# A change to a kernel

A Trainium2 kernel in Tile. Each change is traced through the code before it is run; then its result is given, and at the end why.

## The inputs

From the reference program:

~~~python
D_MODEL = 2048
BATCH = 1
SEQ = 1024
DEPTH = 1
PLE_DIM = 256
D_MIX = D_MODEL
D_GLA = D_MIX // 2
D_SB = D_MIX - D_GLA
GLA_HEADS = 4
GLA_DK = (D_GLA // 2) // GLA_HEADS
GLA_DV = D_GLA // GLA_HEADS
GLA_GATE_RANK = 16
GLA_TAU = 16.0
GLA_CHUNK = 64
SB_HEADS = 8
SB_DH = D_SB // SB_HEADS
SB_BLOCK = 128
EPS = 1e-6
GLA_QK = GLA_HEADS * GLA_DK
SPLITS = [GLA_QK, GLA_QK, D_GLA, D_GLA, GLA_GATE_RANK, D_SB, D_SB, D_SB, D_SB]
D_IN = sum(SPLITS)
kernel_name = "hybrid_gla_stickbreaking_parallel_heads"
_drawn_inputs = setup_inputs
def setup_inputs(seed: int = 0) -> dict:
    key = jax.random.key(seed)
    ks = jax.random.split(key, 12)
    f32 = jnp.float32
    x = jax.random.normal(ks[0], (BATCH, SEQ, D_MODEL), f32)
    p = jax.random.normal(ks[1], (DEPTH, BATCH, SEQ, PLE_DIM), f32)
    g_pre = 1.0 + 0.02 * jax.random.normal(ks[2], (DEPTH, D_MODEL), f32)
    w_in = jax.random.normal(ks[3], (DEPTH, D_MODEL, D_IN), f32) * D_MODEL ** -0.5
    w_a2 = jax.random.normal(ks[4], (DEPTH, GLA_GATE_RANK, GLA_QK), f32) * GLA_GATE_RANK ** -0.5
    b_a = 0.1 * jax.random.normal(ks[5], (DEPTH, GLA_QK), f32)
    g_gla_head = 1.0 + 0.02 * jax.random.normal(ks[6], (DEPTH, GLA_DV), f32)
    w_out = jax.random.normal(ks[7], (DEPTH, D_MIX, D_MODEL), f32) * D_MIX ** -0.5
    g_post = 1.0 + 0.02 * jax.random.normal(ks[8], (DEPTH, D_MODEL), f32)
    w_ple_gate = jax.random.normal(ks[9], (DEPTH, D_MODEL, D_MODEL), f32) * D_MODEL ** -0.5
    b_ple_gate = 0.02 * jax.random.normal(ks[10], (DEPTH, D_MODEL), f32)
    w_ple_proj = jax.random.normal(ks[11], (DEPTH, PLE_DIM, D_MODEL), f32) * PLE_DIM ** -0.5
    return {"x": x, "p": p, "g_pre": g_pre, "w_in": w_in, "w_a2": w_a2, "b_a": b_a,
            "g_gla_head": g_gla_head, "w_out": w_out, "g_post": g_post,
            "w_ple_gate": w_ple_gate, "b_ple_gate": b_ple_gate, "w_ple_proj": w_ple_proj}
def setup_inputs(seed=0):
    import zlib
    import numpy as np
    out = dict(_drawn_inputs(seed))
    spreads = {}
    factors = {}
    for name, (base, spread) in spreads.items():
        noise = np.random.default_rng([zlib.crc32(name.encode()), seed]).standard_normal(out[name].shape)
        drawn = base * np.exp(spread * noise) if base else spread * noise
        out[name] = __import__('jax').numpy.asarray(drawn.astype(out[name].dtype))
    for name, factor in factors.items():
        out[name] = (out[name] * factor).astype(out[name].dtype)
    return out
~~~

## The kernel

This version passes the check below. Parts that the changes do not touch are left out, as marked.

~~~python
from collections import deque
import functools
import heapq
import itertools
import numpy as np
import concourse.bass as bass
from concourse import mybir
from concourse._compat import with_exitstack
F32 = mybir.dt.float32
F32R = mybir.dt.float32r
U8 = mybir.dt.uint8
U16 = mybir.dt.uint16
AF = mybir.ActivationFunctionType
ALU = mybir.AluOpType
P = 128
D = 2048
T = 1024
HT = 512
KT = D // P
HALVES = (0, 1)
GLA_HEADS = 4
SB_HEADS = 8
DK = 128
TAU = 16.0
EPS = 1e-6
PLE = 256
LEVELS = (64, 32, 16, 8, 4, 2, 1)
OFF_GQ, OFF_GK, OFF_GV, OFF_GG, OFF_LR = 0, 512, 1024, 2048, 3072
OFF_SQ, OFF_SK, OFF_SV, OFF_SG = 3088, 4112, 5136, 6160
def unit_offsets():
    offs = []
    for h in range(GLA_HEADS):
        offs += [OFF_GK + P * h, OFF_GQ + P * h, OFF_GV + 2 * P * h, OFF_GV + 2 * P * h + P]
    for h in range(SB_HEADS):
        offs += [OFF_SK + P * h, OFF_SQ + P * h, OFF_SV + P * h]
    return offs
RATE_GLA = 1.0
W0, W1, W2 = 3, 6, 1
RATE_SB = 0.9
W3 = 10
V_MID, V_END, VW = ("X", "X"), ("E", "E"), 3
L1, L2, PERIOD = 8, 8, 5
W = 2 * HT
KP = KT // 2
LAG = 10
RATE_BG = 0.5
RATE_TAIL = 1.1
LAST_11 = 4
PACE_QKV, PACE_TAIL = 15, 4
@with_exitstack
def layer(ctx, tc, xT, w_in, w_gate, w_lr, w_a2, b_a, g_pre, g_head, w_out, g_post,
          w_g, b_g, w_p, pT, ident, masks, sel_in, out):
    nc = tc.nc
    V, A, G, PE = nc.vector, nc.scalar, nc.gpsimd, nc.tensor
    dma = nc.sync.dma_start
    dma2 = nc.sync.dma_start
    const = ctx.enter_context(tc.tile_pool(name="const", bufs=1))
    def gap(pool, n):
        pool.tile([P, n // 4], F32, name=f"gap{len(gaps)}")
        gaps.append(n)
    gaps = []
    gap(const, 128)
    act = ctx.enter_context(tc.tile_pool(name="act", bufs=1))
    top = ctx.enter_context(tc.tile_pool(name="top", bufs=1, side="right"))
    gap(top, 224)
    w_open = tc.tile_pool(name="w", bufs=4, side="right")
    wpool = w_open.__enter__()
    dram = ctx.enter_context(tc.tile_pool(name="dram", bufs=1, space=bass.MemoryType.DRAM))
    psum = ctx.enter_context(tc.tile_pool(name="psum", bufs=1, space=bass.MemoryType.PSUM))
    serial = [0]
    def nm(base):
        serial[0] += 1
        return f"{base}_{serial[0]}"
    def ps(tag):
        bufs = {"dn": 4, "z": 2, "t": 1, "o": 1}[tag]
        return psum.tile([P, HT], F32, tag=tag, name=nm(tag), bufs=bufs)
    def load_const(ap, dt=F32):
        t = const.tile(list(ap.shape), dt, name=nm("c"))
        dma(t, ap)
        return t
    def mm(o, lhsT, rhs, start, stop):
        PE.matmul(o, lhsT, rhs, start=start, stop=stop)
    def f(t):
        return t.bitcast(F32)
    A.preload_act_table_set("natural_log_exp_and_others")
    gpre_s = load_const(g_pre)
    gap(const, 192)
    ones_r = const.tile([P, P], F32R, name="ones_r")
    def split(hi, lo, src, eng=None):
        A.activation(hi, src, AF.Copy)
        (eng or V).tensor_tensor(lo, src, f(hi), op=ALU.subtract)
    def raw_tile():
        return wpool.tile([P, HT], F32, tag="raw", name=nm("raw"), bufs=2)
    new_raw = [raw_tile]
    turn_raw = [0]
    lo_eng = [V]
    def wload(src):
        n = src.shape[-1]
        with tc.high_priority(offset=700):
            raw = new_raw[turn_raw[0] % len(new_raw)]()
            turn_raw[0] += 1
            hi = wpool.tile([P, HT], F32R, tag="hi", name=nm("hi"))
            lo = wpool.tile([P, HT], F32R, tag="lo", name=nm("lo"))
            dma(raw[:, :n], src)
            split(hi[:, :n], lo[:, :n], raw[:, :n], lo_eng[turn_raw[0] % len(lo_eng)])
        return hi, lo
    def act_wide(hf, kp):
        return (act.tile([P, W], F32R, tag=f"h{hf}_{kp}", name=nm("ah")),
                act.tile([P, W], F32R, tag=f"l{hf}_{kp}", name=nm("al")))
    def part(t, k):
        return t[:, (k % 2) * HT:(k % 2 + 1) * HT]
    def parts(pairs):
        return [tuple(part(t, i) for t in pair) for pair in pairs for i in range(2)]
    def dense(wsrc, acts, halves, evac):
        out_ps = {hf: ps("dn") for hf in halves}
        for q in range(KT // 4):
            hi, lo = wload(wsrc[q])
            for kk in range(4):
                k = 4 * q + kk
                sl = slice(kk * P, (kk + 1) * P)
                for hf in halves:
                    ah, al = acts[hf][k]
                    mm(out_ps[hf], hi[:, sl], ah, k == 0, False)
                    mm(out_ps[hf], lo[:, sl], ah, False, False)
                    mm(out_ps[hf], hi[:, sl], al, False, k == KT - 1)
                if k < KT - 1:
                    step()
        for hf in halves:
            with tc.high_priority(offset=300):
                evac(hf, out_ps[hf])
        step()
    urgent, jobs, beside = deque(), deque(), deque()
    rate = [0.0, 0.0]
    pace = [0, PACE_QKV]
    def advance(queue):
        while queue:
            if next(queue[0], None) is not None:
                return True
            queue.popleft()
        return False
    def step():
        advance(urgent)
        pace[0] += 1
        if pace[0] % pace[1] == 0:
            advance(beside)
        rate[0] += rate[1]
        while rate[0] >= 1.0:
            rate[0] -= 1.0
            advance(jobs)
    def column_sums(z, src, hi, lo):
        split(hi, lo, src)
        mm(z, ones_r, hi, True, False)
        mm(z, ones_r, lo, False, True)
    def rsqrt_mean(acc, n, dst, new):
        z = ps("z")
        column_sums(z, acc, new(F32R), new(F32R))
        a, y, t = new(), new(), new()
        V.tensor_scalar(a, z, 1.0 / n, EPS, op0=ALU.mult, op1=ALU.add)
        A.activation(y, a, AF.Ln)
        A.activation(y, y, AF.Exp, scale=-0.5)
        V.tensor_tensor(t, y, y, op=ALU.mult)
        V.tensor_tensor(t, t, a, op=ALU.mult)
        V.tensor_scalar(t, t, -0.5, 1.5, op0=ALU.mult, op1=ALU.add)
        V.tensor_tensor(dst, y, t, op=ALU.mult)
    def new_rstd(hf):
        return const.tile([P, HT], F32, tag=f"rstd{hf}", name=nm("rstd"))
    rstd = {}
    def U(n):
        return [w_in[n, q] for q in range(4)]
    x_act = {hf: [None] * KT for hf in HALVES}
    pair = {}
    acc = {}
    lr_ps = {0: ps("t"), 1: ps("o")}
    first = [{hf: ps("dn") for hf in HALVES} for _ in range(2)]
    with tc.tile_pool(name="start", bufs=1) as sp:
        ones = sp.tile([P, P], F32, name="ones")
        V.memset(ones, 1.0)
        V.tensor_copy(ones_r, ones)
        warm = ps("z")
        for _ in range(14):
            mm(warm[:, :P], ones, ones, True, True)
        lr_raw = sp.tile([P, KT, 16], F32, name="lr_raw")
        lr_w = sp.tile([P, KT, 32], F32, name="lr_w")
        dma(lr_raw, w_lr)
        G.memset(lr_w, 0.0)
        V.tensor_tensor(lr_w[:, :, :16], lr_raw,
                        gpre_s.rearrange("p (k o) -> p k o", o=1).to_broadcast([P, KT, 16]), op=ALU.mult)
        raws = {hf: [] for hf in HALVES}
        squares_left = deque()
        def square(hf, k, raw):
            if k == 0:
                acc[hf] = sp.tile([P, HT], F32, name=f"acc{hf}")
                A.activation(acc[hf], raw, AF.Square)
                return
            sq = sp.tile([P, HT], F32, tag=f"sq{hf}", name=nm("sq"), bufs=2)
            A.activation(sq, raw, AF.Square)
            (V if hf == 0 else G).tensor_tensor(acc[hf], sq, acc[hf], op=ALU.add)
        for q in range(4):
            w = [wload(w_in[n, q]) for n in range(2)]
            for kk in range(4):
                k = 4 * q + kk
                sl = slice(kk * P, (kk + 1) * P)
                for hf in HALVES:
                    raw = sp.tile([P, HT], F32, tag="xraw", name=nm("xraw"), bufs=20)
                    dma(raw, part(xT[hf, k // 2], k))
                    raws[hf].append(raw)
                    if k % 2 == 0:
                        pair[hf] = act_wide(hf, k // 2)
                    ah, al = (part(t, k) for t in pair[hf])
                    x_act[hf][k] = (ah, al)
                    A.activation(ah, raw, AF.Copy, scale=gpre_s[:, k:k + 1])
                    V.scalar_tensor_tensor(al, raw, gpre_s[:, k:k + 1], f(ah), op0=ALU.mult,
                                           op1=ALU.subtract)
                    squares_left.append((hf, k, raw))
                    if len(squares_left) > LAG:
                        square(*squares_left.popleft())
                    for n in range(2):
                        mm(first[n][hf], w[n][0][:, sl], ah, k == 0, False)
                        mm(first[n][hf], w[n][1][:, sl], ah, False, False)
                        mm(first[n][hf], w[n][0][:, sl], al, False, k == KT - 1)
                    if kk == 3:
                        for g in range(4):
                            PE.matmul(lr_ps[hf][32 * g:32 * g + 32], lr_w[:, 4 * q + g], raws[hf][4 * q + g],
                                      start=q == 0, stop=q == 3, tile_position=(0, 32 * g))
        idn, gpost_s, bg_s, ba_s, ghead_s = (load_const(a) for a in (ident, g_post, b_g, b_a, g_head))
        gap(const, 64)
        while squares_left:
            square(*squares_left.popleft())
        with tc.high_priority(offset=300):
            for hf in HALVES:
                rstd[hf] = new_rstd(hf)
                rsqrt_mean(acc[hf], D, rstd[hf],
                           lambda dt=F32: sp.tile([P, HT], dt, tag="rs", name=nm("rs"), bufs=5))
    o_d = [[dram.tile([P, W], F32, name=f"o_d{kp}_{hf}") for kp in range(KP)] for hf in HALVES]
    og_d = [[dram.tile([P, W], F32, name=f"og_d{n}_{hf}") for n in range(KP)] for hf in HALVES]
    keep = ctx.enter_context(tc.tile_pool(name="keep", bufs=1, reuse_waits="tile"))
    with tc.tile_pool(name="att", bufs=1, reuse_waits="tile") as ap:
        BUFS = {"u": 12, "E": 2, "X": 2, "s": 2, "q": 1, "v": 1, "b": 1, "st": 2, "o": 1, "eb": 4}
        GLA_BUFS = {"a2": 1, "a2h": 1, "a2c": 1, "lr": 1, "kt": 1, "o2": 1, "mask": 1}
        SB_BUFS = {"E2": 2, "s2": 2}
        own = [tc.tile_pool(name="gla", bufs=1, reuse_waits="tile")]
        own.append(own[0].__enter__())
        def to_sb():
            own[0].__exit__(None, None, None)
            own[0] = tc.tile_pool(name="sb", bufs=1, reuse_waits="tile")
            own[1] = own[0].__enter__()
        def at(tag, shape=(P, HT), dt=F32):
            pool, bufs = (ap, BUFS[tag]) if tag in BUFS else (own[1], {**GLA_BUFS, **SB_BUFS}[tag])
            return pool.tile(list(shape), dt, tag=tag, name=nm(tag), bufs=bufs)
        eb_gap = []
        lrT = at("lr", dt=F32R)
        mask_s = at("mask", (P, P + 640), U8)[:, :P + 512]
        sel = at("E")
        dma(sel[:, :P + 2], sel_in)
        sel_r = at("X", (P, P), F32R)
        V.tensor_copy(sel_r, sel[:, :P])
        pick = const.tile([P, 2], F32, name="pick")
        gap(const, 224)
        V.tensor_copy(pick, sel[:, P:P + 2])
        mask_f = at("E")
        dma(mask_f, masks)
        V.tensor_copy(mask_s[:, P:], mask_f)
        V.tensor_copy(mask_s[:, :P], idn)
        def evac_plain(dst, scale=None):
            def go(hf, p):
                dst[hf] = at("u")
                if scale is None:
                    V.tensor_tensor(dst[hf], p, rstd[hf], op=ALU.mult)
                else:
                    V.scalar_tensor_tensor(dst[hf], p, scale, rstd[hf], op0=ALU.mult, op1=ALU.mult)
            return go
        def evac_turned(dst, parts):
            def go(hf, p):
                vt = at("v")
                V.tensor_tensor(vt, p, rstd[hf], op=ALU.mult)
                if parts == 1:
                    dst[hf] = at("u")
                else:
                    dst[hf] = (at("u", dt=F32R), at("u", dt=F32R))
                urgent.append(turn(vt, dst[hf], parts))
            return go
        def turn_by_dma(src, n, mid, tag):
            pl = at(mid, (P, 2 * n), U16)
            A.activation(pl.rearrange("p (two n) -> p two n", two=2),
                         src.bitcast(U16)[:, :2 * n].rearrange("p (n two) -> p two n", two=2), AF.Copy)
            tt = at(tag, (P, 2 * n), U16)
            nc.sync.dma_start(tt.rearrange("p (c t) -> p c t", t=P), pl, transpose=True)
            return tt.rearrange("p (two c t) -> p two c t", two=2, t=P)
        def turn(vt, dst, parts):
            w = turn_by_dma(vt, HT, V_MID[parts - 1], V_END[parts - 1])
            for _ in range(VW):
                yield 1
            full = dst if parts == 1 else at("o")
            V.tensor_copy(full.bitcast(U16).rearrange("p (c t two) -> p two c t", c=4, two=2), w)
            if parts == 2:
                split(*dst, full)
            yield 1
        def ch(t, c):
            return t[:, c * P:(c + 1) * P]
        def gla(h, kp, qp, vp):
            while urgent:
                yield 1
            a2, a2h, a2c = at("a2", (P, P)), at("a2h", (P, P), F32R), at("a2c", (P, P), F32R)
            dma2(a2, w_a2[:, h * P:(h + 1) * P])
            split(a2h, a2, a2)
            V.tensor_scalar(a2, a2, pick[:, 1:2], None, op0=ALU.mult)
            V.scalar_tensor_tensor(a2c, f(a2h), pick[:, 0:1], a2, op0=ALU.mult, op1=ALU.add)
            S = None
            for hf in HALVES:
                rows = slice(64 * hf, 64 * hf + 64)
                k, q = kp[hf], qp[hf]
                lg = ps("z")
                mm(lg, a2c[rows], lrT[rows], True, True)
                bias = ba_s[:, h:h + 1]
                b = at("b")
                V.tensor_scalar(b, lg, bias, 0.0, op0=ALU.add, op1=ALU.min)
                e = at("E")
                A.activation(e, lg, AF.Abs, bias=bias)
                A.activation(e, e, AF.Exp, scale=-1.0)
                A.activation(e, e, AF.Ln, bias=1.0)
                V.tensor_tensor(b, b, e, op=ALU.subtract)
                for c in range(4):
                    V.tensor_tensor_scan(ch(b, c), ch(b, c), ch(b, c), initial=0.0,
                                         op0=ALU.add, op1=ALU.bypass)
                sc = at("s")
                G.memset(sc, 0.0)
                qe = at("q")
                A.activation(qe, b, AF.Exp, scale=1.0 / TAU)
                b3 = b.rearrange("p (c t) -> p c t", c=4)
                if not eb_gap:
                    eb_gap.append(gap(ap, 128))
                eb = at("eb", (P, 4))
                V.tensor_copy(eb, qe[:, P - 1::P])
# ... lines 334 to 341 left out
                def cut(t, hl):
                    r = t.rearrange("p (n two h) -> p n two h", two=2, h=hl)
                    return r[:, :, 0, :], r[:, :, 1, :]
                def factors(hl):
                    n = HT // (2 * hl)
                    b_lo, b_hi = cut(b, hl)
                    ref = b_lo[:, :, hl - 1:hl].to_broadcast([P, n, hl])
# ... lines 349 to 358 left out
                def upper(t, hl):
                    r = t.rearrange("p (c n two h) -> p c n two h", c=4, two=2, h=hl)
                    return r[:, :, :, 1, :]
                def mask(i, hl):
                    n = 64 // hl
                    m = mask_s[:, P + i * 64:P + (i + 1) * 64].rearrange("p (o n h) -> p o n h", o=1, h=hl)
                    return m.to_broadcast([P, 4, n, hl])
                def level(li, x):
                    hl = LEVELS[li]
                    z = ps("z")
                    n = P - hl
                    for c in range(4):
                        mm(z[:n, c * 64:(c + 1) * 64].rearrange("p (n h) -> p n h", h=hl), ch(x, c)[:, :n],
                           cut(ch(x, c), hl)[1], True, True)
                    V.copy_predicated(upper(sc[:n], hl), mask(li, hl)[:n],
                                      z[:n, :256].rearrange("p (c n h) -> p c n h", c=4, h=hl))
                def sums(src):
                    n = src.shape[-1]
                    hi, lo = at("X", dt=F32R), at("E", dt=F32R)
                    split(hi[:, :n], lo[:, :n], src)
                    return hi[:, :n], lo[:, :n]
                def add_up(hi, lo):
                    n = hi.shape[-1]
                    z = ps("z")
                    mm(z[:, :n], ones_r, hi, True, False)
                    mm(z[:, :n], ones_r, lo, False, True)
                    return z
                def prep_diag():
                    e = at("E")
                    V.tensor_tensor(e, k, q, op=ALU.mult)
                    return sums(e)
                def put_diag(x):
                    c4 = "p (c t) -> p c t"
                    V.copy_predicated(sc.rearrange(c4, c=4),
                                      mask_s[:, :P].rearrange(c4, c=1).to_broadcast([P, 4, P]),
                                      add_up(*x).rearrange(c4, c=4))
                def prep_one():
                    e = at("E", (P, 256))
                    b_lo, b_hi = (v[:, :, 0] for v in cut(b, 1))
                    V.tensor_tensor(e, b_hi, b_lo, op=ALU.subtract)
                    A.activation(e, e, AF.Exp, scale=1.0 / TAU)
                    V.tensor_tensor(e, e, cut(k, 1)[0][:, :, 0], op=ALU.mult)
                    V.tensor_tensor(e, e, cut(q, 1)[1][:, :, 0], op=ALU.mult)
                    return sums(e)
                def put_one(x):
                    z = add_up(*x)[:, :256].rearrange("p (c n h) -> p c n h", c=4, h=1)
                    V.copy_predicated(upper(sc, 1), mask(6, 1), z)
                def prep_two():
                    x_lo, x_hi = cut(factors(2), 2)
                    e = at("E")
                    e3 = e.rearrange("p (s n h) -> p s n h", s=2, h=2)
                    V.tensor_tensor(e3[:, 0], x_lo, x_hi, op=ALU.mult)
                    V.tensor_tensor(e3[:, 1], x_lo[:, :, ::-1], x_hi, op=ALU.mult)
                    return sums(e)
                def put_two(x):
                    z = add_up(*x).rearrange("p (s c n h) -> p s c n h", s=2, c=4, h=2)
                    V.copy_predicated(upper(sc, 2), mask(5, 2), z[:, 0])
                    V.copy_predicated(upper(sc, 2), mask(7, 2), z[:, 1])
# ... lines 417 to 428 left out
                for i in range(len(terms)):
                    if i + 1 < len(terms):
                        xs.append(terms[i + 1][0]())
                    for _ in range(W2 if i < 4 else 1):
                        yield 1
                    terms[i][1](xs[i])
                    yield 1
                ot = (at("o"), at("o2"))
                for pr in range(2):
                    op = ps("o").rearrange("p (v t) -> p v t", v=2)
                    for c in (2 * pr, 2 * pr + 1):
# ... lines 440 to 444 left out
                        if not (hf == 1 and c == 3):
# ... lines 446 to 449 left out
                            if S is None:
                                A.activation(S1, ds[:, :256], AF.Copy)
                            else:
                                V.scalar_tensor_tensor(S1, S, eb[:, c:c + 1], ds[:, :256],
                                                       op0=ALU.mult, op1=ALU.add)
                            S = S1
# ... lines 456 to 466 left out
                tags = iter("XEXEX")
                rsqrt_mean(sq, 256, r, lambda dt=F32: at(next(tags), dt=dt))
                for dv in range(2):
                    V.scalar_tensor_tensor(ot[dv], ot[dv], ghead_s[:, dv:dv + 1], r,
                                           op0=ALU.mult, op1=ALU.mult)
                    dma2(part(o_d[hf][h], dv), ot[dv])
        def sb():
# ... lines 474 to 476 left out
            def pause(n):
                for _ in range(n):
                    tick[0] += 1
                    while later and later[0][0] <= tick[0]:
                        heapq.heappop(later)[2]()
                    yield 1
            def at_tick(t, fn):
                heapq.heappush(later, (tick[0] + t, len(order), fn))
                order.append(0)
            order = []
            items = [(hf, pr, c0) for hf in HALVES for pr in range(2)
                     for c0 in range(HT * hf, -1, -HT)]
            for h in range(SB_HEADS):
                while h not in sb_ready or (h == 0 and urgent):
                    yield from pause(1)
                kp, qp, vp = sb_ready.pop(h)
                if h == 0:
                    to_sb()
                kh, kl, qs, carry, accum = {}, {}, {}, {}, {}
                for hf, tag in ((0, "b"), (1, "q")):
                    kh[hf] = at(tag, dt=F32R)
                    kl[hf] = at("u", dt=F32R)
                    split(kh[hf], kl[hf], kp[hf])
                    yield from pause(1)
                def query(hf, qi):
                    if (hf, qi) not in qs and qi < 4:
                        t = at("st", (P, 256), F32R)
                        split(t[:, :P], t[:, P:], ch(qp[hf], qi))
                        qs[hf, qi] = t
                    return qs.get((hf, qi))
                def scores(hf, qi, c0):
                    S = (4 * hf + qi + 1) * P
                    n = min(S, c0 + HT) - c0
                    z = ps("z")
                    t, kf = query(hf, qi), c0 // HT
                    mm(z[:, :n], t[:, :P], kh[kf][:, :n], True, False)
                    mm(z[:, :n], t[:, :P], kl[kf][:, :n], False, False)
                    mm(z[:, :n], t[:, P:], kh[kf][:, :n], False, True)
                    query(hf, qi + 1)
                    kq = at("X", (P, HT + 64))[:, :HT + 1]
                    tag = "E2" if qi % 2 else "E"
                    sg = at(tag)
                    A.activation(kq[:, :n], z[:, :n], AF.Sigmoid, scale=-scale)
                    A.activation(sg[:, :n], z[:, :n], AF.Sigmoid, scale=scale)
                    if c0 == HT * hf:
                        G.memset(kq[:, n:n + 1], 1.0)
                        for t, fill in ((kq, 1.0), (sg, 0.0)):
                            G.affine_select(out=t[:, n - P:n], in_=t[:, n - P:n],
                                            pattern=[[-1, P]], compare_op=ALU.is_gt,
                                            fill=fill, base=0, channel_multiplier=1)
                    else:
                        V.tensor_copy(kq[:, n:n + 1], carry[qi])
                    rev = kq[:, 0:n][:, ::-1]
                    V.tensor_tensor_scan(rev, rev, rev, initial=kq[:, n:n + 1],
                                         op0=ALU.mult, op1=ALU.bypass)
                    if c0 > 0:
                        carry[qi] = at("eb", (P, 4))[:, 0:1]
                        V.tensor_copy(carry[qi], kq[:, 0:1])
                    V.tensor_tensor(sg[:, :n], sg[:, :n], kq[:, 1:n + 1], op=ALU.mult)
                    return turn_by_dma(sg, n, "X", tag), n
                def turned(out, g, parts):
                    wt = at("v")
                    to = wt.bitcast(U16).rearrange("p (i j t two) -> p two i j t", i=2, j=2, two=2)
                    n = 0
                    for j, (w, wn) in enumerate(parts):
                        m = min(2, wn // P - 2 * g)
                        if m > 0:
                            V.tensor_copy(to[:, :, :m, j], w[:, :, 2 * g:2 * g + m])
                            n = max(n, 256 * (m - 1) + P * (j + 1))
                    wh, wl = at("s", dt=F32R), at("s2", dt=F32R)
                    split(wh[:, :n], wl[:, :n], wt[:, :n])
                    out.extend((wh, wl, n))
                def values(h, vp, accum, item, g, last, w):
                    hf, pr, c0 = item
                    if hf not in accum:
                        accum[hf] = ps("ot"[hf])
                    op, (wh, wl, n) = accum[hf], w
                    for i in range(2):
                        m = min(256, n - 256 * i)
                        reg = op[:, pr * 256:pr * 256 + m]
                        c = 2 * g + i
                        vh, vl = (ch(x, c) for x in vp[c0 // HT])
                        wi = slice(256 * i, 256 * i + m)
                        begin = c0 == HT * hf and c == 0
                        mm(reg, vh, wh[:, wi], begin, False)
                        mm(reg, vl, wh[:, wi], False, False)
                        mm(reg, vh, wl[:, wi], False, last and i == 1)
                    if last and pr == 1:
                        ot = at("o")
                        o4 = ot.rearrange("p (a j t) -> p a j t", a=2, j=2)
                        a4 = op.rearrange("p (a j t) -> p a j t", a=2, j=2)
                        for j in range(2):
                            A.activation(o4[:, :, j], a4[:, :, 1 - j], AF.Copy)
                        dma2(part(o_d[hf][4 + h // 2], h), ot)
                for item in items:
                    hf, pr, c0 = item
                    rows = [scores(hf, 2 * pr, c0)]
                    yield from pause(1)
                    rows.insert(0, scores(hf, 2 * pr + 1, c0))
                    groups = rows[0][1] // 256
                    for g in range(groups):
                        w = []
                        at_tick(L1 + 2 * g, functools.partial(turned, w, g, rows))
                        at_tick(L1 + L2 + 2 * g, functools.partial(
                            values, h, vp, accum, item, g, c0 == 0 and g == groups - 1, w))
                    yield from pause(PERIOD)
            while later:
                yield from pause(1)
        sb_ready = {}
        def low_rank(hf):
            rows, rest = slice(64 * hf, 64 * hf + 64), slice(64 * hf + 32, 64 * hf + 64)
            t, hi, lo = at("v"), at("s", dt=F32R), at("s", dt=F32R)
            V.tensor_tensor(t, lr_ps[hf], rstd[hf], op=ALU.mult)
            split(hi, lo, t)
            for _ in range(W3):
                yield 1
            z = ps("z")
            mm(z, sel_r, hi, True, False)
            mm(z, sel_r, lo, False, True)
            A.activation(lrT[rows], z[rows], AF.Copy)
            V.tensor_tensor(lrT[rest], z[rest], f(lrT[rest]), op=ALU.subtract)
        sx_d = {n: [dram.tile([P, W], F32, name=f"{n}x_d{i}") for i in range(4)] for n in ("S1", "S2", "S3", "S4")}
        def x_sums():
            def x_part(hf, k):
                t = at("u")
                dma2(t, part(xT[hf, k // 2], k))
                return t
            def keep(name, k, t):
                dma2(part(sx_d[name][k // 2], k), t)
            for k in range(8):
                g, g8 = gpre_s[:, k:k + 1], gpre_s[:, k + 8:k + 9]
                s1, a21 = x_part(1, k + 8), x_part(1, k)
                A.activation(s1, s1, AF.Copy, scale=g8)
                V.scalar_tensor_tensor(s1, a21, g, s1, op0=ALU.mult, op1=ALU.add)
                keep("S1", k, s1)
                yield 1
                a11 = x_part(0, k)
                A.activation(a11, a11, AF.Copy, scale=g)
                V.scalar_tensor_tensor(a21, a21, g, a11, op0=ALU.mult, op1=ALU.subtract)
                keep("S3", k, a21)
                yield 1
                V.tensor_tensor(a11, a11, s1, op=ALU.subtract)
                keep("S2", k, a11)
                yield 1
                a12 = x_part(0, k + 8)
                V.scalar_tensor_tensor(a12, a12, g8, a11, op0=ALU.mult, op1=ALU.add)
                keep("S4", k, a12)
                yield 1
        rate[1] = RATE_GLA
        heads = [[{}, {}, {}, {}] for _ in range(GLA_HEADS)] + [[{}, {}, {}] for _ in range(SB_HEADS)]
        flat = [(h, i) for h, g in enumerate(heads) for i in range(len(g))]
        for u, (h, i) in enumerate(flat):
            dst = heads[h][i]
            if i == 1 and h < GLA_HEADS:
                ev = evac_plain(dst, float(DK) ** -0.5)
            elif i >= 2:
                ev = evac_turned(dst, 1 if h < GLA_HEADS else 2)
            else:
                ev = evac_plain(dst)
            if u == 5:
                beside.append(x_sums())
            if u < 2:
                for hf in HALVES:
                    with tc.high_priority(offset=1500):
                        dst[hf] = at("u")
                        A.activation(dst[hf], first[u][hf], AF.Copy, scale=1.0 if u == 0 else float(DK) ** -0.5)
                for hf in HALVES:
                    with tc.high_priority(offset=600):
                        V.tensor_tensor(dst[hf], dst[hf], rstd[hf], op=ALU.mult)
                if u == 1:
                    urgent.extend(low_rank(hf) for hf in HALVES)
            else:
                dense(U(u), x_act, HALVES, ev)
            if i == len(heads[h]) - 1:
                if h < GLA_HEADS:
                    jobs.append(gla(h, heads[h][0], heads[h][1], heads[h][2:]))
                else:
                    sb_ready[h - GLA_HEADS] = heads[h]
                    if h == GLA_HEADS:
                        jobs.append(sb())
                    rate[1] = RATE_SB if h > GLA_HEADS else rate[1]
        u1_d = dram.tile([P, W], F32, name="u1_d")
        c11_d = [dram.tile([P, W], F32, name=f"c11_d{i}") for i in range(4)]
        g_sets = {"S1": [], "S2": []}
        def x_set(name, hf):
            for k in range(8):
                t = at("u")
                dma2(t, part(sx_d[name][k // 2], k))
                yield 1
                if k % 2 == 0:
                    wides = act_wide(hf, k // 2)
                pair = tuple(part(x, k) for x in wides)
                split(*pair, t)
                g_sets[name].append(pair)
        def small_product(a, src, evac):
            p = ps("dn")
            for q in range(2):
                hi, lo = wload(part(src, q))
                for kk in range(4):
                    k = 4 * q + kk
                    sl = slice(kk * P, (kk + 1) * P)
                    ah, al = a[k]
                    mm(p, hi[:, sl], ah, k == 0, False)
                    mm(p, lo[:, sl], ah, False, False)
                    mm(p, hi[:, sl], al, False, k == 7)
                    if k % 2:
                        step()
            with tc.high_priority(offset=300):
                evac(p)
        u1_s = {}
        def keep_u1(j):
            def go(p):
                if j < 6:
                    if j % 2 == 0:
                        u1_s[j // 2] = keep.tile([P, W], F32, tag="ar", name=nm("ar"), bufs=3)
                    A.activation(part(u1_s[j // 2], j), p, AF.Copy)
                    return
                u1_s[j] = at("u")
                A.activation(u1_s[j], p, AF.Copy)
                dma2(part(u1_d, j), u1_s[j])
            return go
        def keep_11(j, new):
            def go(p):
                t = new()
                V.tensor_tensor(t, p, part(u1_s[j // 2], j) if j < 6 else u1_s[j], op=ALU.add)
                dma2(part(c11_d[j // 2], j), t)
            return go
        while beside:
            advance(beside)
        rate[1], pace[1] = RATE_TAIL, PACE_TAIL
        beside.append(x_set("S2", 1))
        for j in range(8):
            small_product(x_act[0][:8], w_gate[0, 0, j], keep_u1(j))
        while beside:
            advance(beside)
        beside.append(x_set("S1", 0))
        order_11 = (6, 7, 0, 1, 2, 3, 4, 5)
        for j in order_11[:8 - LAST_11]:
            small_product(x_act[0][8:], w_gate[1, 0, j], keep_11(j, lambda: at("u")))
        while urgent or jobs or beside:
            advance(beside)
            advance(urgent) or advance(jobs)
        own[0].__exit__(None, None, None)
    mp = ctx.enter_context(tc.tile_pool(name="mix", bufs=1, reuse_waits="tile"))
    late = [None]
    def mt(tag, bufs, n=W, dt=F32, name=None):
        pool = keep if tag == "ar" else mp if tag in ("wr", "wh", "wl", "cw") else late[0]
        return pool.tile([P, n], dt, tag=tag, name=nm(name or tag), bufs=bufs)
    cw = {}
    def at_cw(j):
        if j % 2 == 0:
            cw[0] = mt("cw", 1)
        return part(cw[0], j)
    for j in order_11[8 - LAST_11:]:
        small_product(x_act[0][8:], w_gate[1, 0, j], keep_11(j, lambda: at_cw(j)))
    w_open.__exit__(None, None, None)
    late[0] = ctx.enter_context(tc.tile_pool(name="late", bufs=1, reuse_waits="tile", side="right"))
    if True:
        slots = [[(1, kp) for kp in range(4, 8)], [(1, kp) for kp in range(4)], [(0, kp) for kp in range(4)]]
        def drams(name, n):
            return [dram.tile([P, W], F32, name=f"{name}{i}") for i in range(n)]
        def state(which):
            return [act.tile([P, W], F32, tag=f"{which}0_{kp}", name=nm("st")) for kp in range(4, 8)]
        def to_slot(s, i, raw):
            pair = act_wide(*slots[s][i])
            split(*pair, raw)
            return pair
        spare = itertools.cycle((("ar", 3), ("ar", 3), ("ar", 3), ("cw", 1)))
        def staged(src):
            t = mt(*next(spare))
            dma2(t, src)
            return t
        def job(gen):
            jobs.append(gen)
        def drain():
            while jobs:
                advance(jobs)
        def add(dst, a, b):
            V.tensor_tensor(dst, a, b, op=ALU.add)
        def sub(dst, a, b):
            V.tensor_tensor(dst, a, b, op=ALU.subtract)
        def wload2(src):
            raw = mt("wr", 4)
            dma(raw, src)
            return raw
        def wsplit(raw):
            hi, lo = mt("wh", 3, dt=F32R), mt("wl", 3, dt=F32R)
            split(hi, lo, raw)
            return hi, lo
        ahead = functools.partial(tc.high_priority, offset=700)
        soon = functools.partial(tc.high_priority, offset=300)
        def product(a, w, mid=None, at=4):
            p = ps("dn")
# ... lines 770 to 781 left out
        def u(j):
            return part(st_u[j // 2], j)
        def v(j):
            return part(st_v[j // 2], j)
        sets = {}
        def fill(name, slot, make):
            pairs = []
            for i in range(4):
                raw = make(i)
                yield 1
                pairs.append(to_slot(slot, i, raw))
                yield 1
            sets[name], sets[name + " pairs"] = parts(pairs), pairs
        def plain(src):
            return lambda i: staged(src[i])
        def both(a, b, op):
            def make(i):
                x, y = staged(a[i]), staged(b[i])
                op(x, x, y)
                return x
            return make
# ... lines 803 to 818 left out
        m_d, s2_d, t2_d, t3_d = drams("m_d", 4), drams("s2_d", 4), drams("t2_d", 8), drams("t3_d", 8)
        c_d = [drams(f"c{hf}_d", KP) for hf in HALVES]
        h_d = [drams(f"h{hf}_d", KP) for hf in HALVES]
        squared = {}
        def squares(hf, c):
            if hf not in squared:
                squared[hf] = mt("acc", 1)
                A.activation(squared[hf], c, AF.Square)
                return
            sq = mt("sq", 1)
            A.activation(sq, c, AF.Square)
            add(squared[hf], sq, squared[hf])
        r = {}
        def norm(hf):
            with tc.high_priority(offset=600):
                r[hf] = new_rstd(hf)
                s0, s1 = part(squared[hf], 0), part(squared[hf], 1)
                add(s0, s0, s1)
                hl = mt("sq", 1, dt=F32R)
                z = ps("z")
                column_sums(z, s0, part(hl, 0), part(hl, 1))
# ... lines 840 to 847 left out
        def stream(hf, kp, c):
            x = staged(xT[hf, kp])
            for n in (2 * kp, 2 * kp + 1):
                V.scalar_tensor_tensor(part(c, n), part(c, n), gpost_s[:, n:n + 1], r[hf],
                                       op0=ALU.mult, op1=ALU.mult)
            add(c, c, x)
            dma2(h_d[hf][kp], c)
            yield 1
        wide = {}
        def gate(n, hf, p, other):
            key = n // 8, hf
            if n % 2 == 0:
                wide[key] = mt("ev", 4)
            z = wide[key]
            with soon():
                add(part(z, n), p, other)
            if n % 2 == 0:
                return
            finish(z, hf, n // 2)
        def finish(z, hf, kp):
            o, g = staged(o_d[hf][kp]), mt("sq", 1)
            z3 = z.rearrange("p (a t) -> p a t", a=2)
            V.tensor_tensor(z3, z3, rstd[hf].rearrange("p (o t) -> p o t", o=1).to_broadcast([P, 2, HT]),
                            op=ALU.mult)
            A.activation(g, z, AF.Silu)
            V.tensor_tensor(z, g, o, op=ALU.mult)
            dma2(og_d[hf][kp], z)
        def gates_11():
            for i in range(4):
                finish(staged(c11_d[i]), 0, i)
                yield 1
        t2_d, t3_d = drams("g2_d", 8), drams("g3_d", 8)
        dma2(st_u[3], u1_d)
        for j in range(8):
# ... lines 882 to 890 left out
            with soon():
                add(u(j), p, part(u1_s[j // 2], j) if j < 6 else u(j))
            p = product(g_sets["S1"], w1)
            with soon():
                add(v(j), p, u(j))
        drain()
        job(fill("S3", 1, plain(sx_d["S3"])))
        job(fill("S4", 2, plain(sx_d["S4"])))
        job(gates_11())
        for j in range(8):
            with ahead():
# ... lines 902 to 914 left out
        drain()
        job(fill("A11", 0, plain(og_d[0])))
        for j in range(8):
            with ahead():
# ... lines 919 to 922 left out
        st_u, st_v = state("h"), state("l")
        job(sums_12())
        for j in range(8):
            with ahead():
# ... lines 927 to 932 left out
        drain()
        job(fill("S3", 0, both(og_d[1], og_d[0], sub)))
        for j in range(8):
            with ahead():
# ... lines 937 to 949 left out
        drain()
        job(fill("A22", 1, plain(og_d[1][4:])))
        job(fill("A12", 2, plain(og_d[0][4:])))
        for j in range(8):
            with ahead():
# ... lines 955 to 964 left out
        drain()
        job(fill("S4", 0, both(og_d[0][4:], s2_d, add)))
        for j in range(8):
            with ahead():
# ... lines 969 to 977 left out
        def stream_1(half, slot):
            pairs = []
            for i in range(4):
                c = staged(c_d[1][4 + i]) if half else st_u[i]
                yield from stream(1, 4 * half + i, c)
                pairs.append(to_slot(slot, i, c))
                yield 1
            sets[half] = parts(pairs)
        norm(1)
        job(stream_1(0, 1))
        for j in range(8):
            with ahead():
# ... lines 990 to 998 left out
        drain()
        job(stream_1(1, 2))
        for j in range(8):
            with ahead():
# ... lines 1003 to 1010 left out
        def load_p(hf):
            raw = staged(pT[hf])
            hi, lo = mt("sq", 1, dt=F32R, name="ph"), mt("acc", 1, dt=F32R, name="pl")
            split(hi, lo, raw)
            p_act[hf] = parts([(hi, lo)])
        def embed(n, hf):
            def go():
                if hf not in p_act:
                    load_p(hf)
                wr, wh, wl = mt("pr", 1, 256), mt("ph", 1, 256, F32R), mt("pl", 1, 256, F32R)
                with tc.high_priority(offset=400):
                    dma2(wr, w_p[n])
                    split(wh, wl, wr)
                z = ps(next(pw_tags))
                for k in range(2):
                    sl = slice(k * P, (k + 1) * P)
# ... lines 1027 to 1032 left out
        def gated(n, hf, p, other, last=False):
# ... lines 1034 to 1038 left out
            add(t, p, other)
            g = mt("g", 1, HT)
            A.activation(g, t, AF.Sigmoid, bias=bg_s[:, n:n + 1])
            V.tensor_tensor(t, pw.pop((n, hf)), g, op=ALU.mult)
# ... lines 1043 to 1048 left out
        def stream_0():
# ... lines 1050 to 1062 left out
            sets["S2"], sets["pairs2"] = parts(s2), s2
        job(stream_0())
        for j in range(8):
            with ahead():
# ... lines 1067 to 1070 left out
        drain()
        job(fill("S1", 1, lambda i: st_v[i]))
        for j in range(8):
            with ahead():
# ... lines 1075 to 1079 left out
        def make_4(i):
            a = staged(h_d[1][4 + i])
            for t in sets["pairs2"][i]:
                add(a, a, f(t))
            return a
        t2_d = drams("u2_d", 8)
        st_v = state("l")
        job(fill("S4", 2, make_4))
        for j in range(8):
            with ahead():
# ... lines 1090 to 1100 left out
        drain()
        job(fill("S3", 0, both(h_d[0], h_d[1], sub)))
        job(fill("A22", 1, plain(h_d[0][4:])))
        for j in range(8):
            with ahead():
# ... lines 1106 to 1110 left out
        for j in range(8):
            with ahead():
# ... lines 1113 to 1115 left out
                w3, w4 = wsplit(t3), wsplit(t4)
            p = product(sets["S3"], w3, embed(8 + j, 0), at=6 if j == 0 else 4)
            with soon():
                gated(8 + j, 0, p, v(j))
# ... lines 1120 to 1123 left out
def units(w):
    n = w.shape[1] // P
    w = w.reshape(4, 4, P, n, P)
    return np.ascontiguousarray(w.transpose(3, 0, 2, 1, 4)).reshape(n, 4, P, 4 * P)
def quarters(w):
    w = w.reshape(2, 8, P, 2, 8, P)
    return np.ascontiguousarray(w.transpose(0, 3, 4, 2, 1, 5)).reshape(2, 2, 8, P, 8 * P)
def columns(v):
    return np.ascontiguousarray(v.reshape(-1, P).T)
def kernel(x, p, g_pre, w_in, w_a2, b_a, g_gla_head, w_out, g_post, w_ple_gate, b_ple_gate,
# ... lines 1134 to 1137 left out
    def c(a):
        return np.ascontiguousarray(np.asarray(a))
    def tokens(a):
        k = a.shape[1] // P
        return c(a.T.reshape(k // 2, 2, P, 2, HT).transpose(3, 0, 2, 1, 4)).reshape(2, k // 2, P, W)
    w = np.asarray(w_in)[0]
    wi = np.concatenate([w[:, o:o + P] for o in unit_offsets()], axis=1)
    a2 = np.asarray(w_a2)[0]
    a2 = np.concatenate([a2] * 8, axis=0)
# ... lines 1147 to 1177 left out
    args = {n: nc.dram_tensor(n, a.shape, mybir.dt.from_np(a.dtype), kind="ExternalInput").ap()
            for n, a in ins.items()}
    out = nc.dram_tensor("out", (2, KP, P, W), F32, kind="ExternalOutput").ap()
# ... lines 1181 to 1183 left out
    o = np.asarray(r.results[0]["out"])
    o = o.reshape(2, KP, P, 2, HT)
    return np.ascontiguousarray(o.transpose(0, 4, 1, 3, 2)).reshape(1, T, D)
~~~

## The check

Each version is built for the chip and then run in the instruction-level simulator with its race detector on. The run must end, and the outputs must be finite and agree with the reference within bounds. A version can fail by a data race, a semaphore race, a deadlock, NaN or inf, wrong values, a read of memory that it has not written, or a refusal by the build. The simulator fills memory that was never written with NaN and refuses most reads of bytes that still belong to an earlier tile. Tile gives a tile its slot at its first write; tiles of one tag take their slots in the order in which the code first writes them, while other ready work may be reordered; a deadlock over slots is found when the kernel is built. The race detector takes semaphore waits and drains, with what follows from them, as order. Queue order serves between TensorE's matmuls and transposes, except in the row-tile case below; on another engine it does not order a compute instruction's write after an earlier compute instruction's read, whatever the distance. It also counts as data races, when nothing orders them, two engines on one PSUM bank and 32-partition quadrant, reads included; two matmuls from different row tiles of one tiling mode into one bank and quadrant; and two Pool instructions in which different Q7 cores both read or both write the same 16 partitions, the cores being counted from each operand's start partition. A wait on an engine's compute instruction covers its earlier compute instructions. Most reads of SBUF or PSUM bytes last written under another tensor's name are refused, padding included.

## Change 1, to the kernel above

~~~diff
--- before.py
+++ after.py
@@ -37,7 +37,7 @@
 RATE_GLA = 1.0
 W0, W1, W2 = 3, 6, 1
 RATE_SB = 0.9
-W3 = 10
+W3 = 4
 V_MID, V_END, VW = ("X", "X"), ("E", "E"), 3
 L1, L2, PERIOD = 8, 8, 5
 W = 2 * HT
@@ -189,7 +189,7 @@
         squares_left = deque()
         def square(hf, k, raw):
             if k == 0:
-                acc[hf] = sp.tile([P, HT], F32, name=f"acc{hf}")
+                acc[hf] = new_rstd(hf)
                 A.activation(acc[hf], raw, AF.Square)
                 return
             sq = sp.tile([P, HT], F32, tag=f"sq{hf}", name=nm("sq"), bufs=2)
@@ -226,11 +226,6 @@
         gap(const, 64)
         while squares_left:
             square(*squares_left.popleft())
-        with tc.high_priority(offset=300):
-            for hf in HALVES:
-                rstd[hf] = new_rstd(hf)
-                rsqrt_mean(acc[hf], D, rstd[hf],
-                           lambda dt=F32: sp.tile([P, HT], dt, tag="rs", name=nm("rs"), bufs=5))
     o_d = [[dram.tile([P, W], F32, name=f"o_d{kp}_{hf}") for kp in range(KP)] for hf in HALVES]
     og_d = [[dram.tile([P, W], F32, name=f"og_d{n}_{hf}") for n in range(KP)] for hf in HALVES]
     keep = ctx.enter_context(tc.tile_pool(name="keep", bufs=1, reuse_waits="tile"))
@@ -583,6 +578,15 @@
             while later:
                 yield from pause(1)
         sb_ready = {}
+        def norm_first(hf):
+            for _ in range(4 if hf == 0 else 2):
+                yield 1
+            tags = iter("XEXEX")
+            rsqrt_mean(acc[hf], D, acc[hf], lambda dt=F32: at(next(tags), dt=dt))
+            rstd[hf] = acc[hf]
+            for i in range(2):
+                t = heads[0][i][hf]
+                V.tensor_tensor(t, t, rstd[hf], op=ALU.mult)
         def low_rank(hf):
             rows, rest = slice(64 * hf, 64 * hf + 64), slice(64 * hf + 32, 64 * hf + 64)
             t, hi, lo = at("v"), at("s", dt=F32R), at("s", dt=F32R)
@@ -640,11 +644,8 @@
                     with tc.high_priority(offset=1500):
                         dst[hf] = at("u")
                         A.activation(dst[hf], first[u][hf], AF.Copy, scale=1.0 if u == 0 else float(DK) ** -0.5)
-                for hf in HALVES:
-                    with tc.high_priority(offset=600):
-                        V.tensor_tensor(dst[hf], dst[hf], rstd[hf], op=ALU.mult)
                 if u == 1:
-                    urgent.extend(low_rank(hf) for hf in HALVES)
+                    urgent.extend(job(hf) for job in (norm_first, low_rank) for hf in HALVES)
             else:
                 dense(U(u), x_act, HALVES, ev)
             if i == len(heads[h]) - 1:
~~~

### Trace

1. The diff, in order.
- Hunk 1: `W3` goes from 10 to 4, the yields in `low_rank`.
- Hunk 2: `acc[hf]` moves from pool `sp` to `new_rstd(hf)`, pool `const`, tag `rstd{hf}`, [128, 512] F32.
- Hunk 3: the early `rsqrt_mean` block goes, with its five `rs` tiles in `sp` and the first writes of `rstd[hf]`.
- Hunk 4: a generator `norm_first(hf)` computes the norm in place in `acc[hf]`, scratch from tags "XEXEX" of pool `att`, PSUM tag `z`; it binds `rstd[hf]` and scales `heads[0][0][hf]` and `heads[0][1][hf]`.
- Hunk 5: the multiply of the first two units by `rstd` goes; `urgent` now holds norm_first(0), norm_first(1), low_rank(0), low_rank(1).

2. Is `rstd[hf]` bound in Python before it is used? `step()` advances `urgent` once. Unit u=2 is the first `dense`; it calls `step()` for k = 0..14, then evacuates. Steps 1 to 4 yield in norm_first(0). Step 5 runs its body and, since `advance` pops an ended generator and goes on, takes the first yield of norm_first(1). Step 6 is the second yield. Step 7 runs norm_first(1)'s body and starts low_rank(0), whose four yields are steps 7 to 10. Step 11 ends low_rank(0) and starts low_rank(1), with yields at 11 to 14; step 15 ends it. The evacuation comes after step 15, and both keys exist by step 7. low_rank reads `rstd[hf]` at steps 7 and 11. Name order holds.

3. Do closures and names resolve? `heads` is assigned in the same function before the loop that runs the generators. `job` in the generator expression is local to that expression, so the later `def job` does not interfere. `new_rstd` is defined before the `start` pool opens. Nothing fails here.

4. `acc[hf]` in `const`: who writes it first? `A.activation(acc[hf], raw, AF.Square)` at k = 0, then 15 additions per half. The tag had one buffer and the same size before, taken later. The later `norm` calls `new_rstd(hf)` again and takes the slot after the tile's last reader, as before. Space does not grow, and `sp` loses tiles.

5. In-place use: `rsqrt_mean(acc[hf], D, acc[hf], ...)`. The reads of `acc` are in `split(hi, lo, src)`: ScalarE writes hi, VectorE writes lo. The only write is the last line, `V.tensor_tensor(dst, y, t, ...)`, which depends on z and so on both reads. Tile tracks that write-after-read. The scaling in place of `heads[0][i][hf]` has the same operand in and out at the same addresses, [128, 512] F32, legal on VectorE. It follows the copies from `first[u][hf]` and precedes the readers in gla(0), which waits on `while urgent`.

6. Scratch slots: which tiles does the norm take? `rsqrt_mean` calls `new` in this order: hi → X, lo → E, a → X, y → E, t → X. `BUFS` gives E: 2 and X: 2. The question is what else holds those tags at that time.

7. Tag E. `sel = at("E")` is read by the copies to `sel_r` and `pick`; `mask_f = at("E")` is read by `V.tensor_copy(mask_s[:, P:], mask_f)`. Neither is read by anything that waits on the norm. Both slots come free, and lo and y fit.

8. Tag X. `sel_r = at("X", (P, P), F32R)` is written by `V.tensor_copy(sel_r, sel[:, :P])` in the setup, before any norm tile of that tag. Its readers are `mm(z, sel_r, hi, True, False)` and `mm(z, sel_r, lo, False, True)` in `low_rank`, once per half. The tile is small but occupies one of the two X slots until the matmuls of low_rank(1). Call that slot X0; X1 is free.

9. norm_first(0) run by hand. hi takes X1. The two matmuls of `column_sums` read it, and then X1 is free. `V.tensor_scalar(a, z, ...)` writes a; it needs z, so hi has been read by then, and a can take X1. y takes an E slot. Next is `V.tensor_tensor(t, y, y, op=ALU.mult)`, the first write of t, tag X. X0 is held by `sel_r`, X1 by a.

10. Can a be released before t is written? The last reader of a is `V.tensor_tensor(t, t, a, op=ALU.mult)`, which reads t as well, so it comes after t's first write. X1 cannot come free first.

11. Can `sel_r` be released before t is written? Its last readers need hi and lo of low_rank, made from `V.tensor_tensor(t, lr_ps[hf], rstd[hf], ...)`. For half 0, `rstd[0]` is `acc[0]` after `dst = y * t`, which needs t of step 9. So X0 waits on this t, and this t waits on X0 or X1. The circle closes: t → slot → `sel_r` released → low_rank → `rstd[0]` → t. Reordering of ready work cannot break it, since every edge is a data dependence or a slot.

12. Would a different slot policy help? Taking any free slot gives the blockage at t, the third X tile. A strict rotation would block no later. Neither leaves a slot for t, since `sel_r` and a must both be live when t is first written.

13. Did the code before avoid it? Its early norm used tag `rs` with five buffers in `sp`, so no X tile was wanted there. The other user of "XEXEX", in `gla`, begins after `while urgent`, when low_rank(1) has ended and `sel_r` is dead; there hi, a and t fit two slots. The removed block thus carried the separate scratch that made the order workable.

14. Remaining places. Low_rank's `s` tiles (two buffers) and `v` (one buffer) are released per half in trace order. The `z` tag has two banks, and each norm's z is read by `V.tensor_scalar` before more are needed. The shorter `W3` changes only the interleaving.

15. Forecast: the fault of step 11 is certain on every schedule, and it is found when slots are assigned in the build, ahead of any simulated value. Three tiles (`sel_r`, a, t) must be live in tag X at once with two buffers, so the version stops in a deadlock over slots.

Verdict before the run: it deadlocks (chance of passing: 3 in 100).

### Result

The version deadlocked.

~~~text
DeadlockException: Deadlock detected!
Tile a2_613_3056 (needed by I-3059, InstDMACopy from kernel.py::299) is waiting for a slot of tag 'a2' of pool 'gla' (bufs=1); all of that tag's slots are held by a2_413_2087.
Tile a2c_415_2089 (needed by I-2094, InstTensorScalarPtr from kernel.py::302) is waiting for a slot of tag 'a2c' of pool 'gla' (bufs=1); all of that tag's slots are held by a2c_217_1127.
Tile X_156_780 (needed by I-784, InstTensorTensor from kernel.py::161) is waiting for a slot of tag 'X' of pool 'att' (bufs=2); all of that tag's slots are held by X_137_694, X_154_778.
Tile dn_205_1057 (needed by I-1065, InstMatmult from kernel.py::82) is waiting for a slot of tag 'dn' of pool 'psum' (bufs=4); all of that tag's slots are held by dn_143_727, dn_144_728, dn_183_919, dn_184_920.
Tile hi_239_1231 (needed by I-1234, InstActivation from kernel.py::90) is waiting for a slot of tag 'hi' of pool 'w' (bufs=4); all of that tag's slots are held by hi_208_1060, hi_213_1095, hi_226_1159, hi_232_1195.
Tile raw_258_1347 (needed by I-1350, InstDMACopy from kernel.py::104) is waiting for a slot of tag 'raw' of pool 'w' (bufs=2); all of that tag's slots are held by raw_238_1230, raw_249_1291.
If the tiles on a line above must be live at the same time, raise bufs= for their tag or give some of them another tag.
  line 1182, in kernel: with tile.TileContext(nc) as tc:
~~~

## Trying a fix

Steps 8 to 11 found this fault. X_156_780, needed by I-784 at line 161, is the norm's `t`; the holders X_137_694 and X_154_778 are `sel_r` and `a`. Only the last scratch tag is at fault, and `v` is idle then.

~~~diff
--- before.py
+++ after.py
@@ -582,5 +582,5 @@
             for _ in range(4 if hf == 0 else 2):
                 yield 1
-            tags = iter("XEXEX")
+            tags = iter("XEXEv")
             rsqrt_mean(acc[hf], D, acc[hf], lambda dt=F32: at(next(tags), dt=dt))
             rstd[hf] = acc[hf]
~~~

With `t` in `v`, `hi` and `a` take turns in the X slot beside `sel_r`. The `v` tiles follow in order: both norms, both low_rank halves, then the evacuation of unit 2; none waits on a later one. The tag already has this size, so space does not grow. What remains is a fault hidden by the deadlock, such as the changed order of tiles in `const` or the in-place norm. Chance of passing: 88 in 100.

The patched version passed the check.

The pass confirms that one tag was enough: `sel_r` and `a` keep the two `X` slots and `t` goes to `v`. It cures the fault and keeps every hunk of the change, though no run tested a hunk alone, and the patched version was not run on a chip. It adds one order: the `v` tile of `low_rank(0)` now takes its slot only after `norm_first(1)` has read its `t` for the last time. The "XEXEX" in `gla` needs no mending, as it starts after `while urgent`.

## Why change 1 failed

The rule that decides is in the message: a tile waits for a free slot of its tag, and tiles that must be live together need as many slots. `BUFS` gives `"X": 2`.

The lines on `dn`, `a2`, `a2c`, `hi` and `raw` are likely queues behind the norm, since evacuations multiply by `rstd[hf]`. Before the change, the scratch came from `rs` with `bufs=5` in `sp`, away from `sel_r`.

On a chip. The build stops while the instructions are being ordered, so no program exists and nothing reaches a chip.

The trace in hindsight. The forecast was right, by the true cause, and steps 8 to 11 decided it.

Step 9 is false in "The two matmuls of `column_sums` read it": one matmul reads hi, `mm(z, ones_r, hi, True, False)`, and the other reader is the subtraction in `split`, through `f(hi)`; the second matmul reads lo. Its conclusion stands, because a needs z and z needs both.

The result settles that the build stops at t, as step 12 left between two slot policies: a already had its slot. The patched version moved t alone and passed, so nothing else in the change fails the check.

To carry over. When a computation is moved later and its scratch is given tags of a shared pool, list the tiles of each tag still live at every first write, including a constant parked there whose last reader depends on the result being computed.
